# A change to a kernel

A Trainium2 kernel in raw Bass. Each change is traced through the code before it is run; then its result is given, and at the end why.

## The inputs

From the reference program:

~~~python
D_MODEL = 1024
BATCH = 1
SEQ = 256
DEPTH = 2
HEAD_DIM = 64
N_FOX = 6
N_DSA = 5
N_SB = 5
N_IDX_HEADS = 8
IDX_DIM = 64
TOPK_MAX = 256
N_MEM = 256
N_CA_HEADS = 4
CA_HEAD_DIM = 128
D_FF = 2816
ROPE_THETA = 10000.0
Q_BLOCK = 128
NORM_EPS = 1e-6
N_BRANCH = 3
HALF_STEP = 0.5
FGATE_BIAS_OFFSET = 3.0
FOX_W = N_FOX * HEAD_DIM
DSA_W = N_DSA * HEAD_DIM
SB_W = N_SB * HEAD_DIM
CA_W = N_CA_HEADS * CA_HEAD_DIM
IN_SPLITS = (3 * FOX_W, N_FOX, 3 * DSA_W, N_IDX_HEADS * IDX_DIM, IDX_DIM, N_IDX_HEADS, 3 * SB_W, N_BRANCH * D_MODEL)
D_IN = 3 * FOX_W + N_FOX + 3 * DSA_W + N_IDX_HEADS * IDX_DIM + IDX_DIM + N_IDX_HEADS + 3 * SB_W + N_BRANCH * D_MODEL
MIX_WIDTH = D_MODEL
SSD_HEADS = 8
SSD_HEAD_DIM = 64
SSD_INNER = SSD_HEADS * SSD_HEAD_DIM
SSD_GROUPS = 2
SSD_STATE = 128
SSD_CONV = 4
SSD_CHUNK = 256
SSD_XBC = SSD_INNER + 2 * SSD_GROUPS * SSD_STATE
SC_HEADS = 4
SC_HEAD_DIM = 64
SC_WIDTH = SC_HEADS * SC_HEAD_DIM
SC_CONV = 3
NSA_HEADS = 4
NSA_HEAD_DIM = 64
def setup_inputs(seed=0):
    out = dict(first_inputs(seed))
    for name, value in second_inputs(seed + 1).items():
        if name != "x":
            out[name + "_2"] = value
    return out
def setup_inputs(seed=0):
    import zlib
    import numpy as np
    out = dict(_drawn_inputs(seed))
    spreads = {}
    factors = {'ca_norm': 6.855,
     'mem_norm': 6.093,
     'ssd_d_2': 5.052,
     'ssd_norm_w_2': 3.205,
     'cmp_k_pos_2': 64.0,
     'cmp_v_pos_2': 28.475,
     'ffn_norm_w_2': 3.147,
     'ffn_conv_b_2': 3.199,
     'final_norm_w_2': 8.691,
     'ffn2_norm': 3.374}
    for name, (base, spread) in spreads.items():
        noise = np.random.default_rng([zlib.crc32(name.encode()), seed]).standard_normal(out[name].shape)
        drawn = base * np.exp(spread * noise) if base else spread * noise
        out[name] = jnp.asarray(drawn.astype(out[name].dtype))
    for name, factor in factors.items():
        out[name] = (out[name] * factor).astype(out[name].dtype)
    return out
~~~

## The kernel

This version passes the check below. Parts that the changes do not touch are left out, as marked.

~~~python
import numpy as np
import concourse.bass as bass
from concourse import mybir
import itertools
from contextlib import ExitStack
F32 = mybir.dt.float32
I32 = mybir.dt.int32
ALU = mybir.AluOpType
ACT = mybir.ActivationFunctionType
AX = mybir.AxisListType
P = 128
D = 1024
S = 256
T = S // P
C = D // P
# ... lines 16 to 19 left out
CA_H, CA_W = 4, 512
# ... lines 21 to 95 left out
    def value(self, name):
        return self.n.get(name, 0)
class Banks:
# ... lines 99 to 112 left out
        b, _ = self.queue.pop(0)
# ... lines 114 to 126 left out
    def set_free(self, queue):
        self.count(len(self.queue))
        self.queue = queue
# ... lines 130 to 132 left out
    def released(self, name="dve_released"):
        return self.n.value(name) + sum(r == name for _, r in self.queue)
def build(nc, io, out, plan, found):
    const_at, _ = constants()
    n_const = sum(w for _, w in const_at.values())
    ctx = ExitStack()
    with ctx:
        ctx.enter_context(nc.allow_non_contiguous_dma(reason="a few broadcast vectors"))
        def sb(name, shape, dt=F32):
            return ctx.enter_context(nc.sbuf_tensor(name, shape, dt))
# ... lines 143 to 145 left out
        hT = sb("hT", [P, C, S])
# ... lines 147 to 151 left out
        work = sb("work", [P, 7680])
# ... lines 153 to 165 left out
        dmask = sb("dmask", [P, T, S])
        bank = [ctx.enter_context(nc.psum_tensor(f"bank{i}", [P, 512], F32)) for i in range(8)]
# ... lines 168 to 173 left out
        class Carve:
            def __init__(self, t, at=0):
                self.t, self.at = t, at
            def __call__(self, *dims):
                w = int(np.prod(dims))
                v = self.t[:, self.at:self.at + w]
                self.at += w
                assert self.at <= self.t.shape[1]
                if len(dims) == 2:
                    return v.rearrange("p (a b) -> p a b", b=dims[1])
                if len(dims) == 3:
                    return v.rearrange("p (a b c) -> p a b c", b=dims[1], c=dims[2])
                return v
        cw = Carve(work)
        guT = cw(22, S)
        cw = Carve(work)
# ... lines 190 to 192 left out
        cw = Carve(work)
        zS, lS, lbS, LS = (cw(N_SB, TRI) for _ in range(4))
        cw = Carve(work)
        csc, cpT = cw(T, CA_H, S), cw(CA_H, T * S)
        cw = Carve(work)
        hsT = cw(C, S)
        memG = ixs
        cw = Carve(work)
# ... lines 201 to 209 left out
        cw = Carve(work)
        mixer_sums = [cw(4, 512) for _ in range(2)] + [oT.rearrange("p (a b) s -> p a (b s)", b=2)]
        ca = Carve(arena)
        cqT, ckT, cv, coT = ca(CA_H, S), ca(CA_H, S), ca(T, CA_W), ca(CA_H, S)
# ... lines 214 to 222 left out
        g3 = gates[:, :, :].rearrange("p a b -> p (a b)")
        cg = Carve(g3)
        mT, cbT, xdt, zE = cg(SSD_H, TRI), cg(2, TRI), cg(T, SSD_W), cg(4, S)
        cg = Carve(g3)
# ... lines 227 to 232 left out
        ca = Carve(arena, 3 * 4 * 512)
        mem_rows, mem_sq = ca(T, D), ca(T, D)
        ang = mem_sq.rearrange("p t (f s) -> p t f s", s=S)[:, :, 0:2, :]
# ... lines 236 to 241 stand in the diff
        ms, rstd, nhalf = cs_(2), cs_(2), cs_(2)
        ms2, rstd2, gg = cs_(2), cs_(2), cs_(C)
# ... lines 244 to 254 left out
        sem = {name: ctx.enter_context(nc.semaphore(name)) for name in (
            [f"weights_in{r}" for r in range(RING)]
            + ["ident_in", "x_in0", "x_in1", "consts_in",
# ... lines 258 to 279 left out
               "sums_made", "pair_read", "pair_staged", "product_done", "snapped", "t_ready", "tg_ready", "turn_done", "turn_kept",
               "halves_turned", "turned_used", "keys_turned", "keys_doubled",
               "rstd2_done", "up_moved",
# ... lines 283 to 289 stand in the diff
               "operand_ready",
               "pool_ready",
               "sin_in", "sin_out",
# ... lines 293 to 295 left out
        def seen(engine, kind):
            i = seen_at.get((engine, kind), 0)
            seen_at[engine, kind] = i + 1
            return bank[where[kind][i]]
        def whole(name, o, count):
            return [(name, i, [(o + P * i, P)]) for i in range(count)]
        FQ, FK, IQ = whole("fq", O_FQ, 3), whole("fk", O_FK, 3), whole("iq", O_IQ, 4)
        DQ, DK, SQ, SK = (whole(name, o, 2) for name, o in (("dq", O_DQ), ("dk", O_DK), ("sq", O_SQ), ("sk", O_SK)))
        DSQ = ("dsq", 2, [(O_DQ + 2 * P, HD), (O_SQ + 2 * P, HD)])
        DSK = ("dsk", 2, [(O_DK + 2 * P, HD), (O_SK + 2 * P, HD)])
        FIRST1 = FQ + FK[0:1]
        GATES = whole("gate", O_G, 24)
        IK = ("ik", 0, [(O_IK, HD), (O_IK, HD)])
        PAIRS1 = (list(zip(IQ, FK[1:3] + SQ)) + list(zip(DQ, SK)) + [tuple(DK), (DSQ, DSK), (IK, GATES[0])]
# ... lines 310 to 327 left out
        TOK2 = [(Z_DT, 8, 0), (Z_VS, HD, 8), (Z_VW, HD, 8 + HD), (Z_NG, 12, 8 + 2 * HD)]
        EARLY = 4
        EARLY_S = 2
# ... lines 331 to 336 stand in the diff
        ORDER2 = (0, 1, 21) + tuple(range(2, 21))
        EARLY2 = 3
        LOADS2 = (0, 1, 3, 2) + tuple(range(4, 22))
# ... lines 340 to 361 left out
        def blocks_up(r):
            w = ring[r][:, :].rearrange("p (c n) -> p c n", n=S)
            return w[:, 0:4, 0:P], w[:, 4:8, 0:P], w[:, 0:4, P:S], w[:, 4:8, P:S]
# ... lines 365 to 367 left out
        def sums_of(i, n_, js, place=sums):
            return [place[i % 3][:, k, 0:js * n_].rearrange("p (j n) -> p j n", n=n_) for k in range(4)]
        def staged(q, j):
            return b4[:, 2 * j + q % 2, :]
        sum_slots = []
# ... lines 373 to 375 left out
        class Loader:
# ... lines 377 to 385 left out
            def cols(self, w, l, parts, used_by):
                r = self.slot(used_by)
                v = ring[r][:, :].rearrange("p (c n) -> p c n", n=S)
                for a, o, width in parts:
                    self.sp.dma_start(v[:, :, a:a + width], w[l, :, o:o + width].rearrange("(c p) n -> p c n", p=P))\
                        .then_inc(sem[f"weights_in{r}"], 16)
            def down(self, w, l, rows, order=None):
                slots = -(-rows // (2 * P))
# ... lines 394 to 449 left out
        def _(sp):
            n = Counts()
            ld = Loader(sp, n)
# ... lines 453 to 463 left out
            for l in range(DEPTH):
# ... lines 465 to 477 left out
                for m in range(0, C, 2):
                    r = ld.slot(("proj_done", 6))
                    v = ring[r][:, :].rearrange("p (m k n) -> p m k n", m=2, k=C)
                    for j in range(2):
                        cols_ = slice((m + j) * P, (m + j + 1) * P)
                        for k0, w, k_n in ((0, "w_fox_out", 3), (3, "w_dsa_out", 2), (5, "w_sb_out", 2)):
                            sp.dma_start(v[:, j, k0:k0 + k_n, :],
                                         io[w][l, 0:k_n * P, cols_].rearrange("(k p) n -> p k n", p=P))\
                              .then_inc(sem[f"weights_in{r}"], 16)
                        for p0, w in ((0, "w_dsa_out"), (HD, "w_sb_out")):
                            sp.dma_start(v[p0:p0 + HD, j, 7, :], io[w][l, 2 * P:2 * P + HD, cols_])\
# ... lines 489 to 498 stand in the diff
                ld.ffn_s(io["ffn2_w_gu"], io["ffn2_w_down"], l)
            for l in range(DEPTH):
                for tiles in SLOTS2A:
                    ld.cols(io["w_in_2"], l, tile_parts(tiles), ("proj_done", len(tiles)))
                ld.cols(io["w_in_2"], l, tok_parts(TOK2), ("proj_done", T))
# ... lines 504 to 527 left out
        class Slots:
            def __init__(self, n):
                self.n, self.g = n, 0
            def next(self, loads):
                r = self.g % RING
                self.g += 1
                name = f"weights_in{r}"
                self.r, self.loaded = r, (name, self.n(name, 16 * loads))
                return ring[r][:, :], (sem[name], self.loaded[1])
# ... lines 537 to 541 left out
        def _(pe):
            n = Counts()
            banks = Banks(n, where)
            slots = Slots(n)
            def free(kind, releaser="dve_released"):
                last = banks.oldest()
                if last:
                    pe.wait_ge(sem[last[0]], last[1])
                return bank[banks.take(kind, releaser)]
            def acc(m):
                return bank[4 + m // 2][:, (m % 2) * S:(m % 2 + 1) * S]
            def up(b, view, a, width, src, first=False, tile=None):
                for k in range(C):
                    if tile is not None and k == C // 2:
                        norm_step(tile - 0.5)
                    if first and k % 2 == 0:
                        pe.wait_ge(sem["xg_ready"], n("xg_ready"))
                    c = chunk_order[0][k] if first else k
                    mm = pe.matmul(b[0:width, 0:S], view[:, c, a:a + width], src[:, c, :],
                                   start=(k == 0), stop=(k == C - 1))
                return mm
# ... lines 563 to 568 left out
            def norm_step(tile):
                two = two_norms[0]
                sums_at, factors_at = (0.5 if late[0] else 0), (1.5 if two else 1)
                if x_turned[0]:
                    sums_at, factors_at = 1, 1.5
                if tile == sums_at:
                    if x_turned[0]:
                        pe.wait_ge(sem["x_kept"], 4)
                    pe.wait_ge(sem["sums_ready"], n("sums_ready"))
                    for src, a in ((hT, 0), (a4, T)) if two else ((hT, 0),):
                        for t in range(T):
                            mm = pe.matmul(bank[4][:, a + t:a + t + 1], src[:, 0, t * P:(t + 1) * P], ones[:, 0:1],
                                           start=True, stop=True)
                    if x_turned[0]:
                        pe.wait_ge(sem["rows1_in"], 16 * 6)
                        mm = pe.transpose(bank[4][:, S:S + P], rows1[:, :], ident)
                    mm.then_inc(sem["mean_summed"], 1)
                elif tile == factors_at:
                    if two:
                        n("rstd_done", 2)
                        pe.wait_ge(sem["rstd2_done"], n("rstd2_done"))
                    else:
                        pe.wait_ge(sem["rstd_done"], n("rstd_done"))
                    for src, a in ((rstd, 0), (rstd2, S)) if two else ((rstd, 0),):
                        for t in range(T):
                            mm = pe.matmul(bank[5][:, a + t * P:a + (t + 1) * P], src[:, t:t + 1].to_broadcast([P, P]),
                                           ident, start=True, stop=True)
                    mm.then_inc(sem["rstd_spread"], 1)
                    two_norms[0] = late[0] = x_turned[0] = False
# ... lines 598 to 600 left out
            def h_known():
                pe.wait_ge(sem["h_ready"], n("h_ready", 2))
            class Down:
# ... lines 604 to 613 left out
                def load(self, s):
                    view, loaded = slots.next(2 if self.rows(2 * s + 1) < P else 1)
# ... lines 616 to 653 left out
                        up(b, view, j * P, P, xg, first=(k == 0), tile=k).then_inc(sem["proj_done"], 1)
                        norm_step(k)
                pe.wait_ge(sem["t_ready"], n("t_ready"))
# ... lines 657 to 665 left out
                    pe.wait_ge(sem["sums_made"], i + 1)
                    if q == 1:
                        pe.wait_ge(sem["dve_released"], first_read)
                    if q >= 2:
                        pe.wait_ge(sem["pair_read"], pairs_read + q - 1)
# ... lines 671 to 718 left out
                        pe.wait_ge(sem["mem_scaled"], n("mem_scaled"))
# ... lines 720 to 769 left out
                pe.wait_ge(sem["t_ready"], n("t_ready"))
# ... lines 771 to 773 left out
                        pe.wait_ge(sem["dve_released"], tiles_read - 2 * EARLY_S + (1 if i == 1 else 2))
# ... lines 775 to 782 left out
                    pe.wait_ge(sem["sums_made"], i + 1)
# ... lines 784 to 798 left out
            def products(seven, snap0, bank_read=None):
                for i, (a, b_, out_, snap, start) in enumerate(seven):
                    if bank_read:
                        bank_read(i)
                    if snap:
                        pe.wait_ge(sem["snapped"], snap0 + snap)
                    for c in range(4):
                        mm = pe.matmul(out_, a[:, c, :], b_[:, c, :], start=(start and c == 0), stop=(c == 3),
                                       skip_group_check=True)
                    mm.then_inc(sem["product_done"], 1)
# ... lines 809 to 821 left out
                pe.wait_ge(sem["t_ready"], n("t_ready"))
# ... lines 823 to 833 left out
                    pe.wait_ge(sem["sums_made"], i + 1)
                    if q == 1:
                        pe.wait_ge(sem["dve_released"], banks.released())
                    if q >= 2:
                        pe.wait_ge(sem["gate_ready"], gate0 + EARLY2 + q - 1)
                        pe.wait_ge(sem["snapped"], snap0 + 5 * (q - 1))
# ... lines 840 to 846 left out
                    pe.wait_ge(sem["snapped"], snap0 + 5 * (last_ - tiles))
# ... lines 848 to 866 left out
                        pe.wait_ge(sem["sums_made"], i + 1)
# ... lines 868 to 944 left out
            def attention1():
                pe.wait_ge(sem["dve_released"], banks.released() - T)
# ... lines 947 to 1014 left out
                for m in range(C):
                    if m == C - 2:
                        wide = banks.narrow()
                    if m % 2 == 0:
                        view, loaded = slots.next(10)
                        view = view.rearrange("p (m k n) -> p m k n", m=2, k=C)
                        pe.wait_ge(*loaded)
# ... lines 1022 to 1025 left out
                    mm.then_inc(sem["proj_done"], 1)
                    if m == 0:
                        pe.wait_ge(sem["dve_released"], outputs_kept)
# ... lines 1029 to 1034 left out
                          .then_inc(sem["proj_done"], 1)
                merged = n.value("operand_ready")
                b11, b12, b21, b22 = hsT[:, 0:4, 0:P], hsT[:, 0:4, P:S], hsT[:, 4:8, 0:P], hsT[:, 4:8, P:S]
                t1, t2, t3, t4 = merged_t
                all_merged, pairs_read = n("t_ready", 2), n.value("pair_read")
                for last_ in wide:
                    pe.wait_ge(sem[last_[0]], last_[1])
                for q in range(4):
                    slots.next(1)
                    a11, a12, a21, a22 = blocks_up(slots.r)
                    i = len(sum_slots)
                    s1, s2, s3, s4 = sums_of(i, P, 4)
                    ra, rb, rc = (bank[k][:, 0:P] for k in SETS[1 - q % 2])
                    pe.wait_ge(sem["sums_made"], i + 1)
                    if q == 0:
                        pe.wait_ge(sem["operand_ready"], merged + 7)
                    if q >= 2:
                        pe.wait_ge(sem["pair_read"], pairs_read + q - 1)
                    snap0 = n.value("snapped")
                    for a, b_, out_, snap, steps, ends in (
# ... lines 1055 to 1058 left out
                        if q == 0 and snap in (1, 3):
                            pe.wait_ge(sem["t_ready"], all_merged - 1 if snap == 1 else all_merged)
                        if snap:
                            pe.wait_ge(sem["snapped"], snap0 + snap)
# ... lines 1063 to 1066 left out
                            mm.then_inc(sem["product_done"], 1)
                    n("snapped", 4)
                    sum_slots.append((slots.loaded, ("product_done", n("product_done", 7)), (slots.r, None, sums)))
                all_read = n("pair_read", 4)
                banks.set_free([(0, None), (1, None), (2, ("pair_read", all_read)), (3, ("pair_read", all_read))])
                chunk_order[0] = tuple(range(C))
# ... lines 1073 to 1098 stand in the diff
                            h = 2 * i + j
                            mm = pe.matmul(b[:, j * S:(j + 1) * S], cqT[:, h, t * P:(t + 1) * P], ckT[:, h, :],
                                           start=True, stop=True)
                        mm.then_inc(sem["attn_done"], 1)
                for j in range(2):
                    tokens(1, 2 * P, memG, "gate_done", "act_released")
# ... lines 1105 to 1120 left out
                weighed = banks.released() - CA_H
                down(coT, CA_H, lambda k: (sem["dve_released"], weighed + k + 1))
            def mixer2():
                def tiles_of(slots_, kind="proj_done", releaser="dve_released", between=None):
                    for tiles in slots_:
                        view, loaded = slots.next(len(tile_parts(tiles)))
                        view = view.rearrange("p (c n) -> p c n", n=S)
                        pe.wait_ge(*loaded)
# ... lines 1129 to 1160 left out
                pe.wait_ge(sem["dve_released"], banks.released() - 2)
# ... lines 1162 to 1171 left out
                for half in range(2):
                    view, loaded = slots.next(2)
                    view = view.rearrange("p (j n) -> p j n", n=P)
                    pe.wait_ge(*loaded)
# ... lines 1176 to 1201 left out
                pe.wait_ge(sem["dve_released"], banks.released() - 2)
# ... lines 1203 to 1338 left out
        def _(act):
# ... lines 1340 to 1357 left out
                        act.wait_ge(sem["product_done"], p0 + product)
                        act.activation(snaps[q % 2][:, k, :], src_, ACT.Copy).then_inc(sem["snapped"], 1)
# ... lines 1360 to 1388 left out
                        act.wait_ge(sem["proj_done"], done)
# ... lines 1390 to 1416 left out
                        act.wait_ge(sem["product_done"], p0 + product)
                        act.activation(snaps[q % 2][:, k, :], src_, ACT.Copy, scale=SCALE1.get(names[j], 1.0))\
                           .then_inc(sem["snapped"], 1)
# ... lines 1420 to 1425 left out
            def not_read(tiles):
                n("proj_done", tiles)
                for _ in range(tiles):
                    seen("act", "proj_done")
# ... lines 1430 to 1464 left out
                        act.wait_ge(sem["product_done"], p0 + product)
                        act.activation(keep[:, k, :], src, ACT.Copy).then_inc(sem["snapped"], 1)
# ... lines 1467 to 1470 left out
            def ffn2_s(l):
# ... lines 1472 to 1502 left out
                for p in range(EARLY2, len(ORDER2) + 1):
                    q = p - EARLY2
                    ra, _, rc = (bank[k][:, 0:P] for k in SETS[1 - q % 2])
                    keep = snaps[p % 2]
# ... lines 1507 to 1509 left out
                            act.wait_ge(sem["product_done"], p0 + product)
                            act.activation(keep[:, k, :], src, ACT.Copy).then_inc(sem["snapped"], 1)
# ... lines 1512 to 1525 left out
                    if p < len(ORDER2):
                        act.wait_ge(sem["product_done"], p0 + 7)
                        act.activation(b4[:, p % 4, 0:P], ra, ACT.Copy).then_inc(sem["snapped"], 1)
                        act.drain()
                        n("product_done", 7)
            def mem_squares(f):
                if f in (5, 6):
                    t = f - 5
                    act.wait_ge(sem["mem_in"], 16)
                    act.activation(mem_sq[:, t, :], mem_rows[:, t, :], ACT.Square, accum_out=mem_ss[:, t:t + 1])\
                       .then_inc(sem["mem_squared"], 1)
# ... lines 1537 to 1576 left out
            for k in range(4):
                act.wait_ge(sem["x_ready"], n("x_ready"))
                b = bank[4 + k][:, :].rearrange("p (c s) -> p c s", s=S)
                act.activation(hT[:, 2 * k:2 * k + 2, :], b, ACT.Square).then_inc(sem["sq_done"], 1)
                act.activation(xT[:, 2 * k:2 * k + 2, :], b, ACT.Copy).then_inc(sem["x_kept"], 1)
            for l in range(DEPTH):
# ... lines 1583 to 1606 left out
                for i in range(N_FOX // 2):
                    act.wait_ge(sem["attn_done"], n("attn_done"))
                    act.activation(oT[:, i, :], seen("act", "attn_done")[:, 0:S], ACT.Copy)\
                       .then_inc(sem["act_released"], 1)
                gate_tiles(18, 2)
                for t in range(T):
# ... lines 1613 to 1625 stand in the diff
                    for t in range(T):
                        act.wait_ge(sem["gate_done"], n("gate_done"))
                        act.activation(cv[:, t, 2 * P * j:2 * P * (j + 1)], seen("act", "gate_done")[:, 0:2 * P],
                                       ACT.Copy).then_inc(sem["act_released"], 1)
                turned(cpT, range(CA_H), T * S)
# ... lines 1631 to 1633 left out
            for l in range(DEPTH):
# ... lines 1635 to 1637 left out
                act.activation(kwT[0:HD, 0, :], kwT[HD:P, 0, :], ACT.Copy).then_inc(sem["keys_doubled"], 1)
# ... lines 1639 to 1644 left out
                act.activation(cmpG, seen("act", "cmp_tile")[:, 0:P], ACT.Copy).then_inc(sem["act_released"], 1)
# ... lines 1646 to 1669 left out
            for half in range(2):
                act.wait_ge(sem["attn_done"], len(tiles) - 2 + 2 * half)
                src = bank[tiles[-3 + 2 * half]][:, :].rearrange("p (a n) -> p a n", n=S)
                act.activation(out_rows[:, 1, :].rearrange("p (a h n) -> p a h n", h=2, n=S)[:, :, half, :], src,
                               ACT.Copy, scale=rstd[:, 1:2]).then_inc(sem["out_scaled"], 1)
# ... lines 1675 to 1677 left out
        def _(pool):
            n = Counts()
            def power(dst, src, w, done="rstd_done"):
                pool.wait_ge(sem["ms_done"], n("ms_done"))
                pool.tensor_tensor(dst, src, nhalf[:, 0:1].to_broadcast([P, w]), ALU.pow).then_inc(sem[done], 1)
# ... lines 1683 to 1693 left out
            def turned_sum(j):
                b11, b12, b21, b22 = guT[:, 2 * j, 0:P], guT[:, 2 * j, P:S], guT[:, 2 * j + 1, 0:P], guT[:, 2 * j + 1, P:S]
                t1, t2, t3, t4 = (Tg[:, j, k, :] for k in range(4))
                pool.tensor_tensor(t1, b12, b11, ALU.subtract)
                pool.tensor_tensor(t3, b22, b12, ALU.subtract)
                pool.drain()
# ... lines 1700 to 1705 stand in the diff
                    turned_sum(j)
                    n("snapped", 4 * (N_F - early) if j == N_J - 1 else 0)
            for l in range(DEPTH):
                power(rstd[:, :], ms[:, :], 2)
                if l == 0:
                    load_memory()
                turned_sums(range(4))
# ... lines 1713 to 1720 stand in the diff
            power(ms2[:, :], ms[:, :], 2)
            def ffn2_s(l):
                gu0, snap0 = n.value("gu_ready"), n.value("snapped")
# ... lines 1724 to 1733 left out
                for p in range(EARLY2, len(ORDER2)):
                    q = p - EARLY2
                    pool.wait_ge(sem["snapped"], snap0 + 5 * q + 4)
                    keep = snaps[p % 2]
# ... lines 1738 to 1758 left out
        def _(v):
# ... lines 1760 to 1764 left out
            def tt(out_, a, b, op):
                return v.tensor_tensor(out_, a, b, op)
# ... lines 1767 to 1777 left out
            def boundary(kind, gained, scale=1.0):
# ... lines 1779 to 1798 left out
                tt(hT[:, 0, :], hT[:, 0, :], hT[:, 1, :], ALU.add).then_inc(sem["sums_ready"], 1)
            def two_factors():
# ... lines 1801 to 1806 left out
                ts(ms[:, :], rstd2[:, :], 1.0 / D, EPS, ALU.mult, ALU.add).then_inc(sem["ms_done"], 1)
# ... lines 1808 to 1813 left out
            def row_means():
                v.wait_ge(sem["mean_summed"], n("mean_summed"))
                ts(ms[:, :], bank[4][:, 0:T], 1.0 / D, EPS, ALU.mult, ALU.add).then_inc(sem["ms_done"], 1)
            def row_factors(between=None):
                row_means()
                if between:
                    between()
                v.wait_ge(sem["rstd_spread"], n("rstd_spread"))
                v.tensor_copy(rbc[:, :], bank[5][:, 0:S])
                v.drain()
            def normed(factors=row_factors):
                factors()
                for k in range(2):
                    tt(hT[:, 4 * k:4 * k + 4, :], xg[:, 4 * k:4 * k + 4, :], spread(4), ALU.mult)\
                        .then_inc(sem["h_ready"], 1)
# ... lines 1829 to 1856 left out
            def mem_work(f):
                if f == 8:
                    v.wait_ge(sem["mem_squared"], n("mem_squared", T))
# ... lines 1860 to 1862 left out
                if f in (10, 11):
                    t = f - 10
                    if t == 0:
                        v.wait_ge(sem["mem_rstd_done"], n("mem_rstd_done"))
                    ins = ts(mem_rows[:, t, :], mem_rows[:, t, :], mem_rstd[:, t:t + 1], None, ALU.mult)
                    if t == T - 1:
                        ins.then_inc(sem["mem_scaled"], 1)
                if 14 <= f < 18:
# ... lines 1871 to 1874 left out
                    if k == 3:
                        v.drain().then_inc(sem["mem_ready"], 1)
# ... lines 1877 to 1886 left out
            def make_sums():
                i = made[0]
                made[0] += 1
                loaded, _, (r, js, place) = sum_slots[i]
                if i >= 3:
                    v.wait_ge(sem[sum_slots[i - 3][1][0]], sum_slots[i - 3][1][1])
                v.wait_ge(sem[loaded[0]], loaded[1])
                a11, a12, a21, a22 = blocks_up(r) if js is None else blocks_down(r, js)
                s1, s2, s3, s4 = sums_of(i, P, 4, place) if js is None else sums_of(i, S, js, place)
                tt(s1, a21, a22, ALU.add)
                tt(s3, a11, a21, ALU.subtract)
                v.drain()
# ... lines 1899 to 1910 stand in the diff
                tt(t2, b22, t1, ALU.subtract)
                v.drain()
                tt(t4, b21, t2, ALU.subtract).then_inc(sem["t_ready"], 1)
            def last_gains():
                v.tensor_copy(gains[:, 16:96], bank[4][:, S + 16:S + 96])
            def ffn_s(between=None, early_=EARLY_S):
# ... lines 1917 to 1920 left out
                        .then_inc(sem["dve_released"], 1)
# ... lines 1922 to 1924 left out
                        .then_inc(sem["dve_released"], 1)
# ... lines 1926 to 1949 left out
                for f in range(early_, N_F):
                    j = f % 4
                    ra, rb, rc = (bank[k][:, 0:P] for k in SETS[f % 2])
                    keep = snaps[f % 2]
                    p0, k0 = n.value("product_done"), n.value("snapped")
                    v.wait_ge(sem["snapped"], k0 + 3)
                    v.wait_ge(sem["product_done"], p0 + 4)
                    tt(a4[:, j, P:S], keep[:, 2, :], rc, ALU.add)
                    v.wait_ge(sem["product_done"], p0 + 6)
                    tt(a4[:, j, 0:P], keep[:, 0, :], rb, ALU.add).then_inc(sem["gate_ready"], 1)
                    make_sums()
                    v.wait_ge(sem["snapped"], k0 + 4)
# ... lines 1962 to 1965 left out
                    v.wait_ge(sem["product_done"], p0 + 7)
                    tt(guT[:, f, 0:P], e4[:, j, 0:P], ra, ALU.mult).then_inc(sem["gu_ready"], 1)
# ... lines 1968 to 1971 left out
            def boundary_s(kind, gained, scale, rope=False, alone=False, last_products=None):
# ... lines 1973 to 1982 left out
                def half(p):
                    def product(where_, part):
# ... lines 1985 to 2050 left out
                        .then_inc(sem["dve_released"], 1)
# ... lines 2052 to 2055 left out
                            .then_inc(sem["dve_released"], 1)
# ... lines 2057 to 2089 left out
                    v.wait_ge(sem["snapped"], k0 + 3)
                    v.wait_ge(sem["product_done"], p0 + 4)
                    tt(a4[:, j, P:S], keep[:, 2, :], rc, ALU.add)
                    v.wait_ge(sem["product_done"], p0 + 6)
# ... lines 2094 to 2112 left out
                    ins.then_inc(sem["dve_released"], 1)
# ... lines 2114 to 2123 left out
                    v.wait_ge(sem["proj_done"], n("proj_done"))
                    stt(DEST1[name][:, i, :], seen("dve", "proj_done")[:, 0:S], SCALE1.get(name, 1.0), rbc[:, :],
                        ALU.mult, ALU.mult).then_inc(sem["dve_released"], 1)
# ... lines 2127 to 2148 left out
                    v.wait_ge(sem["snapped"], k0 + 3)
                    v.wait_ge(sem["product_done"], p0 + 4)
# ... lines 2151 to 2154 left out
                    v.wait_ge(sem["product_done"], p0 + 6)
# ... lines 2156 to 2158 left out
                    v.wait_ge(sem["snapped"], k0 + 4)
                    tt(d1[:, P:S], keep[:, 3, :], keep[:, 1, :], ALU.add)
                    v.wait_ge(sem["product_done"], p0 + 7)
                    ts(d1[:, 0:P], ra, s1, None, ALU.mult).then_inc(sem["pair_read"], 1)
# ... lines 2163 to 2170 left out
                        v.wait_ge(sem["proj_done"], n("proj_done"))
# ... lines 2172 to 2176 left out
                        ins.then_inc(sem["dve_released"], 1)
# ... lines 2178 to 2193 left out
                    v.tensor_copy(d[p0:p1, :], b[p0:p1, 0:S]).then_inc(sem["dve_released"], 1)
# ... lines 2195 to 2202 left out
                 .then_inc(sem["dve_released"], 1)
            def masked(p):
                return p.rearrange("p h (a b) -> p h a b", b=P)[:, :, 0:3:2, :]
            def mixer1(l):
# ... lines 2207 to 2237 left out
                        .then_inc(sem["dve_released"], 1)
# ... lines 2239 to 2253 left out
                        ins.then_inc(sem["dve_released"], 1)
# ... lines 2255 to 2263 left out
                            .then_inc(sem["dve_released"], 1)
# ... lines 2265 to 2301 left out
                            .then_inc(sem["dve_released"], 1)
# ... lines 2303 to 2310 left out
                    over_sum(sc[:, t, 0:N_DSA, 0:w], t, N_DSA, w)
                    v.drain()
                v.drain().then_inc(sem["operand_ready"], 1)
# ... lines 2314 to 2319 stand in the diff
                        tt(a4[:, k, :], gates[:, C * k + m, :], seen("dve", "proj_done")[:, 0:S], ALU.mult)\
                            .then_inc(sem["dve_released"], 1)
                    v.drain()
# ... lines 2323 to 2326 left out
                    t1, t2, t3, t4 = (t_[:, m % 4, :] for t_ in merged_t)
                    if m < 4:
                        tt(t1, hsT[:, m, P:S], hsT[:, m, 0:P], ALU.subtract)
                    else:
                        ins = tt(t2, hsT[:, m, P:S], t1, ALU.subtract)
                        if m == C - 1:
                            ins.then_inc(sem["t_ready"], 1)
# ... lines 2334 to 2336 left out
                        if m == C - 1:
                            ins.then_inc(sem["t_ready"], 1)
                    if m in (2, 4):
                        make_sums()
            def out1(gained):
                for q in range(4):
                    ra, rb, rc = (bank[k][:, 0:P] for k in SETS[1 - q % 2])
# ... lines 2344 to 2351 stand in the diff
                    tt(hi[1], hi[1], keep[:, 1, :], ALU.add)
                    v.drain()
                    v.wait_ge(sem["product_done"], p0 + 4)
                    tt(lo[1], lo[1], rc, ALU.add)
                    v.wait_ge(sem["snapped"], k0 + 4)
                    tt(hi[1], hi[1], keep[:, 3, :], ALU.add)
                    v.wait_ge(sem["product_done"], p0 + 6)
# ... lines 2359 to 2361 left out
                    v.wait_ge(sem["product_done"], p0 + 7)
                    tt(hi[0], hi[0], ra, ALU.add).then_inc(sem["pair_read"], 1)
# ... lines 2364 to 2367 left out
                    n("snapped", 4)
                    if q:
                        add_squares(q - 1)
# ... lines 2371 to 2383 stand in the diff
                        ts(csc[:, t, 2 * i:2 * i + 2, :], seen("dve", "attn_done")[:, :].rearrange("p (h k) -> p h k", h=2),
                           P ** -0.5, None, ALU.mult).then_inc(sem["dve_released"], 1)
                v.drain()
                for t in range(T):
                    less_max(csc[:, t, :, :], t, CA_H, S)
# ... lines 2389 to 2423 left out
                    ins.then_inc(sem["dve_released"], 1)
                def tiles_of(slots_):
                    for name, i, _ in itertools.chain(*slots_):
                        v.wait_ge(sem["proj_done"], n("proj_done"))
# ... lines 2428 to 2436 left out
                    v.wait_ge(sem["proj_done"], n("proj_done"))
# ... lines 2438 to 2463 left out
                                .then_inc(sem["dve_released"], 1)
# ... lines 2465 to 2486 left out
                v.tensor_copy(hid[:, :, :], b[:, 0:32].rearrange("p (i n) -> p i n", n=16)).then_inc(sem["dve_released"], 1)
# ... lines 2488 to 2505 left out
                v.tensor_copy(vcs[0:N_CMP, :], b[0:N_CMP, 16:16 + HD]).then_inc(sem["dve_released"], 1)
# ... lines 2507 to 2513 left out
                        .then_inc(sem["dve_released"], 1)
# ... lines 2515 to 2525 left out
                    ins.then_inc(sem["dve_released"], 1)
# ... lines 2527 to 2537 left out
                       lfn[:, t, :].unsqueeze(2).to_broadcast([P, SSD_H, HD]), ALU.mult).then_inc(sem["dve_released"], 1)
# ... lines 2539 to 2564 left out
                        ALU.mult, ALU.add).then_inc(sem["dve_released"], 1)
# ... lines 2566 to 2592 left out
                    .then_inc(sem["dve_released"], 1)
# ... lines 2594 to 2654 left out
    for _ in range(2):
# ... lines 2656 to 2664 left out
~~~

## The check

Each version is built for the chip and then run in the instruction-level simulator with its race detector on. The run must end, and the outputs must be finite and agree with the reference within bounds. A version can fail by a data race, a semaphore race, a deadlock, NaN or inf, wrong values, a read of memory that it has not written, or a refusal by the build. The simulator fills memory that was never written with NaN and refuses most reads of bytes that still belong to an earlier tile.

## Change 1, to the kernel above

~~~diff
--- before.py
+++ after.py
@@ -236,6 +236,10 @@
         trn = mem_sq.rearrange("p t (f s) -> p t f s", s=S)[:, :, 2:4, :]
         posf = ca(S)
         merged_t = [t_[:, a:a + 2, :].rearrange("p a (b s) -> p (a b) s", s=P) for t_ in (b4, e4) for a in (0, 2)]
+        cw = Carve(work, T * CA_H * S)
+        memory_t = [cw(4, P) for _ in range(4)]
+        cg = Carve(g3)
+        mem_sums = [cg(4, 512) for _ in range(3)]
         Th = work[:, 22 * S:22 * S + 2048].rearrange("p (i c s) -> p i c s", i=4, s=P)
         snaps = [t_[:, :, :].rearrange("p a b -> p (a b)").rearrange("p (i s) -> p i s", s=P) for t_ in (dmask, topw)]
         cs_ = Carve(small)
@@ -283,7 +287,7 @@
                "h_ready",
                "gate_sigmoid",
                "gate_ready",
-               "mem_squared", "mem_rstd_done", "mem_scaled", "mem_ready", "memg_ready",
+               "mem_squared", "mem_rstd_done", "mem_scaled", "mem_ready", "memg_ready", "memt_ready", "weighed",
                "softplus_in", "softplus_out",
                "exp_in", "exp_out",
                "sigmoid_in", "sigmoid_out",
@@ -331,6 +335,7 @@
         EARLY_FIRST = 3
         N_F = D_FF // P
         SETS = ((4, 3, 2), (5, 6, 7))
+        MEM_SETS = ((6, 3, 7), (0, 2, 1), (4, 2, 5), (6, 3, 7))
         PASS = ((0,), (1, 2), (3, 4), (5, 6), (7, 8), (9, 10))
         PASS2 = ((0,), (1, 2), (3, 4), (5, 6), (7, 8), (9,))
         ALONE = ((20, P), (21, D_FF2 % P))
@@ -489,10 +494,9 @@
                               .then_inc(sem[f"weights_in{r}"], 16)
                 for q in range(4):
                     ld.cols(io["w_out"], l, [(0, 2 * P * q, 2 * P)], ("product_done", 7))
-                for j in range(2):
-                    ld.cols(io["ca_w_kv"], l, [(0, 2 * P * j, 2 * P)], ("proj_done", 2))
-                for j in range(2):
-                    ld.cols(io["ca_w_q"], l, [(0, 2 * P * j, 2 * P)], ("proj_done", 2))
+                for w in ("ca_w_kv", "ca_w_q"):
+                    for j in range(2):
+                        ld.cols(io[w], l, [(0, 2 * P * j, 2 * P)], ("product_done", 7))
                 for j in range(2):
                     ld.cols(io["ca_w_kv"], l, [(0, CA_W + 2 * P * j, 2 * P)], ("gate_done", 2))
                 ld.down(io["ca_w_o"], l, CA_W)
@@ -1073,26 +1077,40 @@
                 n("operand_ready", C)
             def memory():
                 pe.wait_ge(sem["memg_ready"], n("memg_ready"))
-                for j in range(2):
-                    view, loaded = slots.next(1)
-                    view = view.rearrange("p (c n) -> p c n", n=S)
-                    pe.wait_ge(*loaded)
-                    for i in range(2):
-                        b = free("proj_done")
-                        up(b, view, i * P, P, memG).then_inc(sem["proj_done"], 1)
-                        norm_step(2 * j + i)
+                pe.wait_ge(sem["memt_ready"], n("memt_ready"))
+                read0 = n.value("pair_read")
+                for q in range(4):
+                    src, (t1, t2, t3, t4) = (memG, memory_t) if q < 2 else (hT, merged_t)
+                    b11, b12, b21, b22 = src[:, 0:4, 0:P], src[:, 0:4, P:S], src[:, 4:8, 0:P], src[:, 4:8, P:S]
+                    slots.next(1)
+                    a11, a12, a21, a22 = blocks_up(slots.r)
+                    i = len(sum_slots)
+                    s1, s2, s3, s4 = sums_of(i, P, 4, mem_sums)
+                    ra, rb, rc = (bank[k][:, 0:P] for k in MEM_SETS[q])
+                    def ahead(k):
+                        if q == 0 and k == 4:
+                            norm_step(0)
+                        if q == 0 and k == 5:
+                            pe.wait_ge(sem["pair_read"], read0)
+                        if q == 1 and k == 0:
+                            norm_step(1)
+                        if q == 2 and k == 0:
+                            pe.wait_ge(sem["t_ready"], n("t_ready"))
+                        if q == 2 and k == 5:
+                            pe.wait_ge(sem["pair_read"], read0 + 2)
+                    pe.wait_ge(sem["sums_made"], i + 1)
+                    if q == 0:
+                        pe.wait_ge(sem["pair_read"], read0 - 1)
+                    products(((a11, b11, ra, 0, True), (s1, t1, rc, 0, True), (s2, t2, ra, 1, False),
+                              (s4, b22, rc, 2, False), (s3, t3, ra, 3, False), (a12, b21, rb, 0, True),
+                              (a22, t4, ra, 4, False)), n.value("snapped"), ahead)
+                    n("snapped", 4)
+                    sum_slots.append((slots.loaded, ("product_done", n("product_done", 7)), (slots.r, None, mem_sums)))
                 n("xg_ready", 4)
-                h_known()
-                for j in range(2):
-                    view, loaded = slots.next(1)
-                    view = view.rearrange("p (c n) -> p c n", n=S)
-                    pe.wait_ge(*loaded)
-                    for i in range(2):
-                        b = free("proj_done")
-                        up(b, view, i * P, P, hT).then_inc(sem["proj_done"], 1)
-                queries = banks.released()
+                all_read = n("pair_read", 4)
+                banks.set_free([(0, None), (1, None), (2, ("pair_read", all_read - 1)), (3, ("pair_read", all_read))])
                 for i in range(2):
-                    pe.wait_ge(sem["dve_released"], queries - 2 + 2 * i)
+                    pe.wait_ge(sem["pair_read"], all_read - 1 + i)
                     for t in range(T):
                         b = free("attn_done")
                         for j in range(2):
@@ -1613,13 +1631,24 @@
                     exps_less_max(sc, t, N_DSA, P * (t + 1))
                 gate_tiles(20, 4)
                 turned(pT, range(N_DSA), TRI)
-                not_read(3 * C + 2 * CA_H)
+                not_read(3 * C)
                 if l == 0:
                     act.wait_ge(sem["mem_ready"], n("mem_ready"))
                 for c in range(C):
                     ins = act.activation(memG[:, c, :], memN[:, c, :], ACT.Copy, scale=gain("mem", l, c))
                 ins.then_inc(sem["memg_ready"], 1)
                 out1()
+                pairs_read = n("pair_read", len(PAIRS1) + 4)
+                n("pair_read", 4)
+                for q in range(4):
+                    if q >= 2:
+                        act.wait_ge(sem["pair_read"], pairs_read + q - 1)
+                    ra, _, rc = (bank[k][:, 0:P] for k in MEM_SETS[q])
+                    p0 = n.value("product_done")
+                    for k, (product, src_) in enumerate(((1, ra), (2, rc), (3, ra), (5, ra))):
+                        act.wait_ge(sem["product_done"], p0 + product)
+                        act.activation(snaps[q % 2][:, k, :], src_, ACT.Copy).then_inc(sem["snapped"], 1)
+                    n("product_done", 7)
                 for t in range(T):
                     exps_less_max(csc, t, CA_H, S)
                 for j in range(2):
@@ -1700,6 +1729,17 @@
                 pool.tensor_tensor(t2, b22, t1, ALU.subtract)
                 pool.drain()
                 pool.tensor_tensor(t4, b21, t2, ALU.subtract).then_inc(sem["tg_ready"], 1)
+            def memory_sums():
+                t1, t2, t3, t4 = memory_t
+                b11, b12, b21, b22 = memG[:, 0:4, 0:P], memG[:, 0:4, P:S], memG[:, 4:8, 0:P], memG[:, 4:8, P:S]
+                pool.wait_ge(sem["weighed"], n("weighed"))
+                pool.wait_ge(sem["memg_ready"], n("memg_ready"))
+                pool.tensor_tensor(t1, b12, b11, ALU.subtract)
+                pool.tensor_tensor(t3, b22, b12, ALU.subtract)
+                pool.drain()
+                pool.tensor_tensor(t2, b22, t1, ALU.subtract)
+                pool.drain()
+                pool.tensor_tensor(t4, b21, t2, ALU.subtract).then_inc(sem["memt_ready"], 1)
             def turned_sums(js, early=EARLY_S):
                 for j in js:
                     pool.wait_ge(sem["gu_ready"], n("gu_ready", 2))
@@ -1713,8 +1753,10 @@
                 if l == 0:
                     power(mem_rstd[:, :], mem_ms[:, :], 2, "mem_rstd_done")
                 turned_sums(range(4, N_J), EARLY_S if l else EARLY_FIRST)
-                n("snapped", 4 * (len(PAIRS1) + 4))
-                for _ in range(3):
+                n("snapped", 4 * (len(PAIRS1) + 8))
+                power(rstd[:, :], ms[:, :], 2)
+                memory_sums()
+                for _ in range(2):
                     power(rstd[:, :], ms[:, :], 2)
                 turned_sums(range(N_J))
             power(rstd[:, :], ms[:, :], 2)
@@ -1899,12 +1941,12 @@
                 tt(s2, s1, a11, ALU.subtract)
                 v.drain()
                 tt(s4, a12, s2, ALU.subtract).then_inc(sem["sums_made"], 1)
-            def turn_h():
+            def turn_h(ts_=[Th[:, k, :, :] for k in range(4)]):
                 for k in range(2):
                     tt(hT[:, 4 * k:4 * k + 4, :], xg[:, 4 * k:4 * k + 4, :], spread(4), ALU.mult)
                 v.drain()
                 b11, b12, b21, b22 = hT[:, 0:4, 0:P], hT[:, 0:4, P:S], hT[:, 4:8, 0:P], hT[:, 4:8, P:S]
-                t1, t2, t3, t4 = (Th[:, k, :, :] for k in range(4))
+                t1, t2, t3, t4 = ts_
                 tt(t1, b12, b11, ALU.subtract)
                 tt(t3, b22, b12, ALU.subtract)
                 v.drain()
@@ -2314,6 +2356,7 @@
                 v.wait_ge(sem["act_released"], n("act_released", 15 + N_FOX + 3))
                 n("act_released", N_DSA)
                 outputs(lambda i: oT[:, (3, 4, 7)[i], :], 3, (0, HD))
+                v.drain().then_inc(sem["weighed"], 1)
                 for m in range(C):
                     for k in range(3):
                         v.wait_ge(sem["proj_done"], n("proj_done"))
@@ -2344,8 +2387,7 @@
                     keep = snaps[q % 2]
                     p0, k0 = n.value("product_done"), n.value("snapped")
                     lo, hi = ([xT[:, 2 * q + j, P * t:P * (t + 1)] for t in range(T)] for j in range(2))
-                    if q < 2:
-                        make_sums()
+                    make_sums()
                     v.wait_ge(sem["snapped"], k0 + 3)
                     tt(lo[0], lo[0], keep[:, 0, :], ALU.add)
                     tt(lo[1], lo[1], keep[:, 2, :], ALU.add)
@@ -2371,13 +2413,29 @@
                 add_squares(3)
                 tt(hT[:, 0, :], hT[:, 0, :], hT[:, 1, :], ALU.add).then_inc(sem["sums_ready"], 1)
             def memory():
-                normed()
-                for h in range(CA_H):
-                    v.wait_ge(sem["proj_done"], n("proj_done"))
-                    v.tensor_copy(ckT[:, h, :], seen("dve", "proj_done")[:, 0:S]).then_inc(sem["dve_released"], 1)
-                for h in range(CA_H):
-                    v.wait_ge(sem["proj_done"], n("proj_done"))
-                    v.tensor_copy(cqT[:, h, :], seen("dve", "proj_done")[:, 0:S]).then_inc(sem["dve_released"], 1)
+                def pair(q):
+                    ra, rb, rc = (bank[k][:, 0:P] for k in MEM_SETS[q])
+                    keep = snaps[q % 2]
+                    d0, d1 = ((ckT, cqT)[q // 2][:, 2 * (q % 2) + j, :] for j in range(2))
+                    p0, k0 = n.value("product_done"), n.value("snapped")
+                    v.wait_ge(sem["snapped"], k0 + 3)
+                    v.wait_ge(sem["product_done"], p0 + 4)
+                    tt(d0[:, P:S], keep[:, 2, :], rc, ALU.add)
+                    v.wait_ge(sem["product_done"], p0 + 6)
+                    tt(d0[:, 0:P], keep[:, 0, :], rb, ALU.add)
+                    v.wait_ge(sem["snapped"], k0 + 4)
+                    tt(d1[:, P:S], keep[:, 3, :], keep[:, 1, :], ALU.add)
+                    v.wait_ge(sem["product_done"], p0 + 7)
+                    v.tensor_copy(d1[:, 0:P], ra).then_inc(sem["pair_read"], 1)
+                    n("product_done", 7)
+                    n("snapped", 4)
+                row_factors(make_sums)
+                turn_h(merged_t)
+                pair(0)
+                pair(1)
+                make_sums()
+                pair(2)
+                pair(3)
                 for i in range(2):
                     for t in range(T):
                         v.wait_ge(sem["attn_done"], n("attn_done"))
~~~

### Trace

1. Hunks in order.
- Views: `memory_t` is four `cw(4, P)` in `work` from 2048. `mem_sums` is three `cg(4, 512)` in `g3`.
- Semaphores `memt_ready` and `weighed` are added.
- `MEM_SETS` names PSUM banks.
- SP: the K and Q weights are released by seven `product_done`.
- PE `memory`: sixteen projection steps become four seven-product groups, with new waits and `set_free`.
- ACT: `not_read(3 * C)`, then four snapshots per group.
- Pool: `memory_sums` is placed between two powers, and the `snapped` count rises.
- DVE: `turn_h(ts_)`, a drain that increments `weighed`, four `make_sums` in `out1`, and `pair(q)` in `memory`.

2. Space and shape. `memory_t` covers work 2048..4096 of 7680. `mem_sums` is 3*2048 = 6144 elements, and 24 gate tiles of 256 are 6144, so the Carve assertion holds if `gates` has that size, as its index `C * k + m` up to 23 suggests. Each `memory_t` view is [P,4,128], as are the `b12 - b11` blocks. `merged_t` is also [P,4,128]. Pool operands are SBUF only.

3. Can Pool and PE block each other? PE waits `memt_ready` before its `norm_step(0)`, and Pool does a `power` before `memory_sums`. If that power were the cross-attention one, the cycle would close. Three powers stand between the first and second FFN's `turned_sums`: mixer norm, memory norm, FFN2 norm. The one before `memory_sums` is the mixer's. Pool then needs `weighed` (DVE, before the merge) and `memg_ready` (ACT, before `out1()`). Neither depends on PE `memory`, so there is no cycle here.

4. Is work 2048..4096 free when Pool writes? `hsT` holds 0..2048 only. Earlier attention probabilities may lie there; `outputs(...)` on DVE uses PE results of those reads, and `v.drain().then_inc(sem["weighed"], 1)` follows it. `cpT` takes 2048..4096 later, from transposes that PE issues after groups 0 and 1. The Trainium skill says matmuls start and complete in program order, so those reads are finished. Where `memG = ixs` lies is left out. It must be disjoint from `csc`, but overlap with 2048..4096 cannot be ruled out from print.

5. Sums by count. The merge makes two (`m in (2, 4)`) for `out1` groups 0 and 1. `out1` q=0,1 makes groups 2 and 3; q=2,3 now makes memory 0 and 1; `row_factors(make_sums)` makes memory 2; the call after `pair(1)` makes memory 3. That is four for four PE groups. Memory 3 reuses the place of memory 0 and waits its `product_done`. Memory 0, 1 and 2 wait `out1` groups 1, 2 and 3, each finished at that point. The gates are last read by DVE merge operations, earlier on the same queue and drained.

6. Ring. Memory 2 is needed in `row_factors`. The old code needed `out1` slot 2 before slot 0 was used, so RING is at least 3. Then memory 0 needs at most `out1` 1 freed, memory 2 at most `out1` 3, memory 3 at most memory 0. All of these are complete by then.

7. Banks for memory q=0, (6,3,7). `out1` used (5,6,7) for q=2 and (4,3,2) for q=3. Waiting `read0 - 1` frees 6 and 7. Product 6 writes bank 3 after `wait read0`. `norm_step(0)`, before product 5, writes bank 4 after `sums_ready`, which DVE posts after the last `out1` read.

8. q=1, (0,2,1). Banks 0 and 1 were set free with None after `out1`; bank 2 is free after `read0`. `norm_step(1)` writes bank 5, last read in `out1` q=2. q=2, (4,2,5): bank 4's means were read before `rstd_done`, and bank 5's factors before `t_ready`. Both precede product 1. Bank 2 is rewritten at k=5 after `read0 + 2`. q=3, (6,3,7): `pair(0)` was covered by that same wait.

9. Snapshots. Group 0 writes `snaps[0]`, whose last reader `out1` q=2 is behind `read0 - 1`. Group 1 writes `snaps[1]`, behind `read0` at q=0 k=5. For q=2 and 3, ACT waits `pairs_read + 1` and `+ 2`. Is the ACT count right? It adds `len(PAIRS1) + 4` and then 4 per layer, matching DVE's increments, provided the left-out ACT code does not count `pair_read` too. That part is not printed.

10. Progress. PE q=0 k=4 needs `sums_ready`. q=1 k=0 needs `rstd_done`, which comes from DVE `row_means`, then Pool's next power. DVE then takes `rstd_spread`, turns `hT`, and posts `t_ready`. PE q=2 needs memory 2's sums and `t_ready`. k=5 needs `pair(1)`, whose group 1 is issued already. q=3 needs the sums made after `pair(1)`. No circle is found.

11. Values. `keep[0]+rb` is a11b11 + a12b21. `keep[2]+rc` and `keep[3]+keep[1]` take the partial sum of `ra` after products 3 and 5 with `rc` complete or at product 2. The last quarter is `ra` after product 7. The PE order waits snaps 1, 2, 3, 4 before each overwrite or addition. The groups open in separate banks, so no start flag clears another's bits. `pair` q//2 selects `ckT`, then `cqT`, with heads 2*(q%2)+j, matching the weight order. The gain and the `P ** -0.5` scale stay where they were.

12. `hT` and `merged_t` rewriting. `turn_h(merged_t)` follows `mean_summed`, a PE increment after all `out1` products and the mean reads, so the old readers are done. `t_ready` is taken once by PE. `h_ready` loses two increments and PE loses `h_known()`, so the counts balance as printed.

13. Counts elsewhere. The eight `proj_done` tiles disappear from PE, DVE and ACT (`not_read(3 * C)`) together. Pool's `snapped` goes from +4 to +8 groups, that is 16 more. SP charges 7 products for each of four slots. After `memory`, bank 2 carries `all_read - 1` (pair 2) and bank 3 `all_read` (pair 3). Scores for heads 0,1 wait `all_read - 1`, after pairs 0 and 2; heads 2,3 wait `all_read`.

14. Does the shift of `i % 3` matter? Four more slots per layer move later sums to other places in `sums` and `mixer_sums`. `coT` at arena 3072..4096 and `guT` in `work` overlap some of those places. The first later `make_sums` calls stand in left-out lines. A call made after its boundary's final product would be safe for every place; no printed line shows one earlier.

15. Weighing. No fault follows from the printed lines. The riskiest new access is Pool's write of `memory_t` over old attention storage, closed by `pool.wait_ge(sem["weighed"], ...)` after the DVE drain. Next is ACT's snapshot reuse, closed by `pairs_read + q - 1`. Residual doubt lies with the place of `ixs`, ACT's unseen `pair_read` counting, and the place shift. The forecast is a pass.

Verdict before the run: it passes the check (chance of passing: 77 in 100).

### Result

The version passed the check. It also gave the right result on a Trainium2 chip.

## Why change 1 passed

A near version failed with a data race:

~~~text
RaceCondition: Single-core race (core 0)
WRITE(dmask) without proper synchronization with prior op READ(dmask) which is DVE instruction #717, but this WRITE is only synchronized with DVE instructions through #715.
Prior Instruction I-16651 : DVE TensorTensor wait:S[product_done]>=258 out=[dt.float32@arena_set+1024:[[11100, 128], [1, 128]]] in=[dt.float32@dmask_set:[[512, 128], [1, 128]], dt.float32@bank3_set:[[512, 128], [1, 128]]] op=AluOpType.add 
Current Instruction I-12197 : ACT Activation wait:S[product_done]>=267 out=[dt.float32@dmask_set:[[512, 128], [1, 128]]] in=[dt.float32@bank4_set:[[512, 128], [1, 128]], 0, 1, 0] func=ActivationFunctionType.Copy  update:S[snapped]++1
~~~

From that version to this one:

~~~diff
--- before.py
+++ after.py
@@ -1639,5 +1639,9 @@
                 ins.then_inc(sem["memg_ready"], 1)
                 out1()
+                pairs_read = n("pair_read", len(PAIRS1) + 4)
+                n("pair_read", 4)
                 for q in range(4):
+                    if q >= 2:
+                        act.wait_ge(sem["pair_read"], pairs_read + q - 1)
                     ra, _, rc = (bank[k][:, 0:P] for k in MEM_SETS[q])
                     p0 = n.value("product_done")
~~~

The easiest break is reuse of the snapshot rows: `keep = snaps[q % 2]`, so group 2 writes `dmask`, which `pair(0)` still reads. PE does not order this. Before group 2's first product it waits for that group's sums and `t_ready`. DVE makes both in `row_factors(make_sums)` and `turn_h(merged_t)`, ahead of `pair(0)`, and `read0 + 2` is waited for only at k == 5. The line that keeps it right is ACT's `act.wait_ge(sem["pair_read"], pairs_read + q - 1)`: for q = 2 it needs `pair(0)` finished, for q = 3 `pair(1)`.

The near version lacks that wait and the two `pair_read` counts. Its message names the pair. The DVE read takes `dmask` and bank 3, writes arena+1024 (`ckT` head 0) and waits for 258. That is `tt(d0[:, 0:P], keep[:, 0, :], rb, ALU.add)` of `pair(0)`, p0 = 252. The ACT write copies bank 4 at 267, which is group 2's first product, p0 = 266, since `MEM_SETS[2]` begins with 4. DVE #717 was covered only through #715. The rule comes from the code and the message: a snapshot may be overwritten only after its DVE reader has finished.

The trace in hindsight. The forecast was right. Step 9 decided it: it names the ACT wait, though not that `t_ready` and the sums precede `pair(0)`. Step 6 is false in "The old code needed `out1` slot 2 before slot 0 was used": PE's group 0 waits only for its own sum (`sums_made` at i + 1), while the sum of group 2 is made by DVE in `out1` at q = 0. So that argument does not bound RING, and the slot bounds that step 6 draws from it are left unproved; the pass covers them. Step 1 is false in "sixteen projection steps": the removed loops make two times two calls of `up` for the keys and as many for the queries, so eight, as step 13 counts. The other recounted numbers agree: 2048..4096, 6144, eight projection tiles, 16 more `snapped`. Steps 4, 9 and 14 rested on left-out lines: the place of `ixs`, ACT's other `pair_read` counts, and the shifted sum places. The pass settles these for the simulator, and the chip gave the right result.

To carry over. When products are moved to double-buffered snapshots, check that the engine writing a snapshot waits for the reader two groups earlier. Check too that a wait on the producing engine is not satisfied before that reader runs.
